# A change to a kernel

A Trainium2 kernel in Tile. Each change is traced through the code before it is run; then its result is given, and at the end why.

## The inputs

From the reference program:

~~~python
D_MODEL = 1024
BATCH = 1
SEQ = 2048
DEPTH = 2
N_MIXERS = 3
BLOCK = 128
NORM_EPS = 1e-6
SB_HEADS = 16
SB_HEAD_DIM = 64
SB_WIDTH = SB_HEADS * SB_HEAD_DIM
MLA_HEADS = 8
MLA_NOPE_DIM = 128
MLA_ROPE_DIM = 64
MLA_QK_DIM = MLA_NOPE_DIM + MLA_ROPE_DIM
MLA_V_DIM = 128
MLA_Q_RANK = 256
MLA_KV_RANK = 128
MLA_WIDTH = MLA_HEADS * MLA_V_DIM
ROPE_THETA = 10000.0
SWA_HEADS = 16
SWA_KV_HEADS = 4
SWA_GROUP = SWA_HEADS // SWA_KV_HEADS
SWA_HEAD_DIM = 64
SWA_WINDOW = 128
SWA_WIDTH = SWA_HEADS * SWA_HEAD_DIM
kernel_name = 'hybrid_sb_mla_swa_gated_trunk'
_drawn_inputs = setup_inputs
def setup_inputs(seed: int = 0) -> dict:
    key = jax.random.key(seed)
    ks = jax.random.split(key, 24)
    sb_in = 4 * SB_WIDTH
    mla_in = MLA_Q_RANK + MLA_KV_RANK + MLA_ROPE_DIM + MLA_WIDTH
    swa_in = SWA_WIDTH + 2 * SWA_KV_HEADS * SWA_HEAD_DIM + SWA_WIDTH
    return {
        'x': jax.random.normal(ks[0], (BATCH, SEQ, D_MODEL), jnp.float32),
        'l0_norm': _gain(ks[1], D_MODEL),
        'l0_w_in': _dense(ks[2], D_MODEL, sb_in),
        'l0_w_out': _dense(ks[3], SB_WIDTH, D_MODEL),
        'l1_norm': _gain(ks[4], D_MODEL),
        'l1_w_in': _dense(ks[5], D_MODEL, mla_in),
        'l1_q_a_norm': _gain(ks[6], MLA_Q_RANK),
        'l1_w_uq': _dense(ks[7], MLA_Q_RANK, MLA_HEADS * MLA_QK_DIM),
        'l1_kv_a_norm': _gain(ks[8], MLA_KV_RANK),
        'l1_w_ukv': _dense(ks[9], MLA_KV_RANK, MLA_HEADS * (MLA_NOPE_DIM + MLA_V_DIM)),
        'l1_q_head_norm': _gain(ks[10], MLA_QK_DIM),
        'l1_k_head_norm': _gain(ks[11], MLA_QK_DIM),
        'l1_w_out': _dense(ks[12], MLA_WIDTH, D_MODEL),
        'l2_norm': _gain(ks[13], D_MODEL),
        'l2_w_in': _dense(ks[14], D_MODEL, swa_in),
        'l2_q_head_norm': _gain(ks[15], SWA_HEAD_DIM),
        'l2_k_head_norm': _gain(ks[16], SWA_HEAD_DIM),
        'l2_sinks': 0.5 * jax.random.normal(ks[17], (SWA_HEADS,), jnp.float32),
        'l2_w_out': _dense(ks[18], SWA_WIDTH, D_MODEL),
        'l3_norm': _gain(ks[19], D_MODEL),
        'l3_w_in': _dense(ks[20], D_MODEL, sb_in),
        'l3_w_out': _dense(ks[21], SB_WIDTH, D_MODEL),
    }
def setup_inputs(seed=0):
    import zlib
    import numpy as np
    out = dict(_drawn_inputs(seed))
    spreads = {}
    factors = {'l0_norm': 4.636,
     'l1_norm': 8.0,
     'l1_q_a_norm': 8.0,
     'l1_kv_a_norm': 8.0,
     'l1_q_head_norm': 8.0,
     'l1_k_head_norm': 8.0}
    for name, (base, spread) in spreads.items():
        noise = np.random.default_rng([zlib.crc32(name.encode()), seed]).standard_normal(out[name].shape)
        drawn = base * np.exp(spread * noise) if base else spread * noise
        out[name] = __import__('jax').numpy.asarray(drawn.astype(out[name].dtype))
    for name, factor in factors.items():
        out[name] = (out[name] * factor).astype(out[name].dtype)
    return out
~~~

## The kernel

This version passes the check below.

~~~python
import math
from contextlib import ExitStack, contextmanager
import numpy as np
import concourse.bass as bass
import concourse.tile as tile
from concourse import mybir
from concourse._compat import with_exitstack
from concourse.masks import make_identity
F32 = mybir.dt.float32
F32R = mybir.dt.float32r
BF16 = mybir.dt.bfloat16
AF = mybir.ActivationFunctionType
ALU = mybir.AluOpType
AX = mybir.AxisListType
PSUM = bass.MemoryType.PSUM
DRAM = bass.MemoryType.DRAM
P = 128
D = 1024
KD = D // P
EPS = 1e-6
NEG = -1.0e30
G = 512
HP0 = 8
H1 = 8
QK1 = 192
class Ref:
    def __init__(self, buf, box, chain=()):
        self.buf, self.box, self.chain = buf, box, chain
    def _with(self, f):
        return Ref(self.buf, self.box, self.chain + (f,))
    def __getitem__(self, idx):
        return self._with(lambda a: a[idx])
    def bitcast(self, dt):
        return self._with(lambda a: a.bitcast(dt))
    def rearrange(self, *args, **kw):
        return self._with(lambda a: a.rearrange(*args, **kw))
    def unsqueeze(self, n):
        return self._with(lambda a: a.unsqueeze(n))
    def broadcast_to(self, shape):
        return self._with(lambda a: a.broadcast_to(shape))
    def resolve(self):
        a = self.buf.tile
        for f in self.chain:
            a = f(a)
        return a
class Buf:
    def __init__(self, shape, ring=None, make=None, tile=None):
        self.shape, self.ring, self.make, self.tile = shape, ring, make, tile
        self.writes, self.reads = [], []
        self.left, self.end = 0, 0.0
    def __getitem__(self, idx):
        idx = idx if isinstance(idx, tuple) else (idx,)
        box = []
        for d, n in enumerate(self.shape):
            i = idx[d] if d < len(idx) else slice(None)
            box.append((i, i + 1) if isinstance(i, int) else i.indices(n)[:2])
        return Ref(self, box, (lambda a: a[idx],))
    def all(self):
        return Ref(self, [(0, n) for n in self.shape])
class Pool:
    def __init__(self, open_, after=(), below=()):
        self.open_, self.after, self.below = open_, after, below
        self.rings, self.left, self.end, self.guard, self.pool = {}, 0, 0.0, None, None
    def tile(self, shape, dt, tag, bufs=1, spare=None):
        if tag not in self.rings:
            self.rings[tag] = Ring(self, bufs, spare)
        ring = self.rings[tag]
        b = Buf(shape, ring, lambda: self.pool.tile(shape, dt, tag=tag, name=tag, bufs=ring.bufs))
        ring.queue.append(b)
        return b
    def ready(self):
        return self.pool is not None or all(p.left == 0 for p in self.after)
    def start(self):
        return max([p.end for p in self.after], default=0.0) if self.pool is None else 0.0
    def enter(self):
        if self.pool is None:
            for p in self.below:
                p.enter()
            for p in self.after:
                if p.guard is not None:
                    p.guard.__exit__(None, None, None)
                    p.guard = None
            self.guard = self.open_()
            self.pool = self.guard.__enter__()
class Ring:
    def __init__(self, pool, bufs, spare):
        self.pool, self.bufs, self.spare = pool, bufs, spare
        self.queue, self.at, self.free = [], 0, [0.0] * bufs
class Op:
    __slots__ = ("eng", "dur", "calls", "deps", "succ", "prio", "ready", "bufs", "idx", "lat")
class Sched:
    LAT = {"pe": 120.0, "act": 120.0, "dve": 180.0, "pool": 150.0, "sp": 2000.0}
    WINDOW = 6000
    def __init__(self):
        self.ops, self.cur, self.pools = [], None, []
    def pool(self, open_, after=(), below=()):
        p = Pool(open_, after, below)
        self.pools.append(p)
        return p
    def add(self, eng, dur, call, outs, ins):
        op = self.cur
        if not isinstance(op, Op):
            op = Op()
            op.eng, op.dur, op.calls, op.deps, op.succ, op.bufs = eng, 0.0, [], set(), [], []
            op.idx = op.prio = len(self.ops)
            op.ready = 0.0
            op.lat = self.LAT[eng]
            self.ops.append(op)
            if self.cur is not None:
                self.cur = op
        op.dur += dur
        op.calls.append(call)
        for refs, write in ((ins, False), (outs, True)):
            for r in refs:
                b = r.buf
                hit = lambda box: all(x0 < y1 and y0 < x1 for (x0, x1), (y0, y1) in zip(box, r.box))
                for box, o in b.writes:
                    if o is not op and hit(box):
                        op.deps.add(o)
                if write:
                    for box, o in b.reads:
                        if o is not op and hit(box):
                            op.deps.add(o)
                if b.ring is not None and b not in op.bufs:
                    op.bufs.append(b)
                    b.left += 1
                    b.ring.pool.left += 1
                (b.writes if write else b.reads).append((r.box, op))
        return op
    @contextmanager
    def group(self):
        self.cur = False
        yield
        self.cur = None
    def spread(self, a, b, lo, hi):
        for i in range(a, b):
            self.ops[i].prio = lo + (i - a + 0.5) / max(b - a, 1) * (hi - lo)
    def issue(self):
        ops = self.ops
        count = {}
        for op in ops:
            count[op] = len(op.deps)
            for d in op.deps:
                d.succ.append(op)
        free = {e: 0.0 for e in self.LAT}
        bus = 0.0
        avail = {e: [] for e in self.LAT}
        held = [op for op in ops if not count[op]]
        done, first, seen = set(), 0, 0
        held.reverse()
        later = []
        while first < len(ops):
            limit = first + self.WINDOW
            while held and held[-1].idx < limit:
                op = held.pop()
                avail[op.eng].append(op)
            if later:
                rest = []
                for op in later:
                    if op.idx < limit:
                        avail[op.eng].append(op)
                    else:
                        rest.append(op)
                later = rest
            best = None
            for e, ready in avail.items():
                pick = None
                for op in ready:
                    t = max(free[e], op.ready)
                    ok = True
                    new = [b for b in op.bufs if b.tile is None]
                    for b in new:
                        r = b.ring
                        m = sum(c.ring is r for c in new)
                        head = any(b is c for c in r.queue[r.at:r.at + m])
                        need = m if head or r.spare is None else m + r.spare
                        if not ((head or r.spare is not None) and len(r.free) >= need and r.pool.ready()):
                            ok = False
                            break
                        t = max(t, sorted(r.free)[m - 1], r.pool.start())
                    if not ok:
                        continue
                    key = (max(t, free[e] + 30.0), op.prio)
                    if pick is None or key < pick[0]:
                        pick = (key, t, op)
                if pick is not None and (best is None or pick[1] < best[1]):
                    best = pick
            if best is None:
                raise RuntimeError("no instruction can be issued")
            _, t, op = best
            avail[op.eng].remove(op)
            for b in op.bufs:
                if b.tile is not None:
                    continue
                r = b.ring
                r.free.remove(min(r.free))
                r.pool.enter()
                b.tile = b.make()
                while r.at < len(r.queue) and r.queue[r.at].tile is not None:
                    r.at += 1
            for c in op.calls:
                c()
            if op.eng == "sp":
                bus = max(bus, t) + op.dur
                free["sp"] = max(t + 475.0, bus - 2000.0)
                end = bus
            else:
                end = free[op.eng] = t + op.dur
            fin = end + op.lat
            for b in op.bufs:
                b.left -= 1
                b.end = max(b.end, fin)
                b.ring.pool.left -= 1
                b.ring.pool.end = max(b.ring.pool.end, t)
                if b.left == 0:
                    b.ring.free.append(b.end)
            for s in op.succ:
                count[s] -= 1
                s.ready = max(s.ready, fin)
                if not count[s]:
                    later.append(s)
            done.add(op)
            while first < len(ops) and ops[first] in done:
                first += 1
        for p in reversed(self.pools):
            if p.guard is not None:
                p.guard.__exit__(None, None, None)
                p.guard = None
def R(x):
    if isinstance(x, Buf):
        return x.tile
    return x.resolve() if isinstance(x, Ref) else x
def refs(*xs):
    return [x.all() if isinstance(x, Buf) else x for x in xs if isinstance(x, (Buf, Ref))]
class Chip:
    def __init__(self, nc, sched):
        self.nc, self.s = nc, sched
        self.eng = {"dve": nc.vector, "pool": nc.gpsimd}
    def mm(self, out, l, r, start, stop, n=G):
        self.s.add("pe", max(n / 2.4, 107.0) + 3.0,
                   lambda: self.nc.tensor.matmul(R(out), lhsT=R(l), rhs=R(r), start=start, stop=stop),
                   refs(out), refs(l, r))
    def turn(self, out, src, ident):
        self.s.add("pe", 109.0, lambda: self.nc.tensor.transpose(R(out), R(src), R(ident)), refs(out), refs(src, ident))
    def act(self, out, src, func, n=G, bias=None, scale=None, accum=None):
        def call():
            kw = {}
            if bias is not None:
                kw["bias"] = R(bias)
            if scale is not None:
                kw["scale"] = R(scale)
            if accum is not None:
                kw["accum_out"] = R(accum)
            self.nc.scalar.activation(R(out), R(src), func, **kw)
        extra = len(refs(bias, scale)) + (accum is not None)
        self.s.add("act", 60.0 + 0.833 * n + 93.0 * extra, call, refs(out, accum), refs(src, bias, scale))
    def tt(self, eng, out, a, b, op, n=G):
        ns = 70.0 + 1.045 * n if eng == "dve" else 155.0 + 2.1 * n
        self.s.add(eng, ns, lambda: self.eng[eng].tensor_tensor(out=R(out), in0=R(a), in1=R(b), op=op),
                   refs(out), refs(a, b))
    def pow(self, out, a, b, n):
        self.s.add("pool", 300.0 + 165.0 * n,
                   lambda: self.nc.gpsimd.tensor_tensor(out=R(out), in0=R(a), in1=R(b), op=ALU.pow),
                   refs(out), refs(a, b))
    def ts(self, eng, out, a, s1, s2, op0=ALU.mult, op1=ALU.mult, n=G):
        ns = 60.0 + 0.6 * n if eng == "dve" else 90.0 + 1.3 * n
        self.s.add(eng, ns, lambda: self.eng[eng].tensor_scalar(out=R(out), in0=R(a), scalar1=R(s1), scalar2=R(s2),
                                                                op0=op0, op1=op1),
                   refs(out), refs(a, s1, s2))
    def stt(self, out, a, s, b, op0, op1, n=G, accum=None):
        def call():
            kw = {} if accum is None else {"accum_out": R(accum)}
            self.nc.vector.scalar_tensor_tensor(out=R(out), in0=R(a), scalar=R(s), in1=R(b), op0=op0, op1=op1, **kw)
        self.s.add("dve", 130.0 + 1.045 * n, call, refs(out, accum), refs(a, s, b))
    def scan(self, out, a, b, init, n=G):
        self.s.add("dve", 90.0 + 2.1 * n,
                   lambda: self.nc.vector.tensor_tensor_scan(R(out), R(a), R(b), initial=R(init), op0=ALU.mult,
                                                             op1=ALU.bypass),
                   refs(out), refs(a, b, init))
    def reduce(self, out, src, op, n=G, negate=False):
        kw = {"negate": True} if negate else {}
        self.s.add("dve", 75.0 + 1.03 * n,
                   lambda: self.nc.vector.tensor_reduce(out=R(out), in_=R(src), axis=AX.X, op=op, **kw),
                   refs(out), refs(src))
    def recip(self, out, src):
        self.s.add("dve", 80.0, lambda: self.nc.vector.reciprocal(R(out), R(src)), refs(out), refs(src))
    def copy(self, eng, out, src, n=G):
        ns = 70.0 + 1.045 * n if eng == "dve" else 120.0 + 3.3 * n
        self.s.add(eng, ns, lambda: self.eng[eng].tensor_copy(R(out), R(src)), refs(out), refs(src))
    def fill(self, out, v):
        self.s.add("pool", 40.0, lambda: self.nc.gpsimd.memset(R(out), v), refs(out), [])
    def dma(self, out, src, kb):
        self.s.add("sp", kb * 1024 / 360.0 + 100.0, lambda: self.nc.sync.dma_start(out=R(out), in_=R(src)),
                   refs(out), refs(src))
HLS = ((0, 0), (0, 1), (1, 0))
@with_exitstack
def trunk(ctx: ExitStack, tc: tile.TileContext, x, w0, wo0, g0, g1, wlat, wgate, gqa, gkva,
          wuq, wukv, gqn, gkn, gqp, gkp, cosd, sins, wo1, out):
    nc = tc.nc
    S = x.shape[0]
    NT = S // P
    NG = S // G
    ctx.enter_context(tc.manual_schedule())
    sched = Sched()
    C = Chip(nc, sched)
    def sb(name, side="left", after=(), below=()):
        return sched.pool(lambda: tc.tile_pool(name=name, bufs=1, side=side, reuse_waits="tile"), after, below)
    const = sb("const")
    ps = sched.pool(lambda: tc.tile_pool(name="ps", bufs=1, space=PSUM))
    dram = ctx.enter_context(tc.tile_pool(name="dram", bufs=1, space=DRAM))
    def scratch(shape, name):
        return Buf(shape, tile=dram.tile(shape, F32, name=name))
    def bank(tag):
        bufs, spare = {"z": (3, None), "t": (2, 1), "av": (1, None), "pj": (2, 1)}[tag]
        return ps.tile([P, G], F32, tag, bufs, spare)
    xn_d = scratch([NG, KD, P, 2, G], "xn_d")
    y_d = scratch([NG, P, HP0, 2, G], "y_d")
    x1_d = scratch([NT, P, D], "x1_d")
    g1_d = scratch([NG, 8, P, G], "g1_d")
    c_d = scratch([NG, P, 3, 2, G], "c_d")
    y1_d = scratch([NG, P, H1, 2, G], "y1_d")
    ident = const.tile([P, P], F32, "ident")
    identb = const.tile([P, P], BF16, "identb")
    sched.add("pool", 1000.0, lambda: make_identity(nc, R(ident)), refs(ident), [])
    C.copy("dve", identb, ident, P)
    mtmp = const.tile([P, P], F32, "mtmp")
    masks = []
    for m, base in enumerate((-1, 0)):
        mask = const.tile([P, P], BF16, f"mask{m}")
        C.fill(mtmp, 0.0)
        sched.add("pool", 300.0,
                  lambda base=base: nc.gpsimd.affine_select(out=R(mtmp), in_=R(mtmp), compare_op=ALU.is_ge, fill=NEG,
                                                            base=base, pattern=[[-1, P]], channel_multiplier=1),
                  refs(mtmp), refs(mtmp))
        C.copy("dve", mask, mtmp, P)
        masks.append(mask)
    half = const.tile([P, 8], F32, "half")
    C.fill(half, -0.5)
    gsb0 = const.tile([P, KD], F32, "gsb0")
    gsb1 = const.tile([P, KD], F32, "gsb1")
    def split(hi, lo, src, n=G, gain=None):
        C.act(hi, src, AF.Copy, n, scale=gain)
        if gain is None:
            C.tt("dve", lo, src, hi.bitcast(F32), ALU.subtract, n)
        else:
            C.stt(lo, src, gain, hi.bitcast(F32), ALU.mult, ALU.subtract, n)
    def split_sb(hi, lo, src, n, eng="pool"):
        C.act(hi, src, AF.Copy, n)
        C.tt(eng, lo, src, hi.bitcast(F32), ALU.subtract, n)
    def rstd(pl, ss, n, dim, name):
        v = pl.tile([P, n], F32, name + "v", 2)
        C.ts("pool", v, ss, 1.0 / dim, EPS, ALU.mult, ALU.add, n)
        r = pl.tile([P, n], F32, name + "r", 2)
        C.pow(r, v, half[:, :n], n)
        return r
    def norm_scale(pl, xts, jtag, jbufs, mixed=False):
        for i in range(4):
            ss = pl.tile([P, 1], F32, "nss", 4)
            junk = pl.tile([P, D], BF16, jtag, jbufs)
            if mixed and i % 2:
                C.stt(junk, xts[i], 1.0, xts[i], ALU.mult, ALU.mult, D, accum=ss)
            else:
                C.act(junk, xts[i], AF.Square, D, accum=ss)
            r = rstd(pl, ss, 1, D, "n")
            if mixed and i % 2:
                C.ts("dve", xts[i], xts[i], r, 1.0, n=D)
            elif mixed:
                C.act(xts[i], xts[i], AF.Copy, D, scale=r)
            else:
                C.ts("pool", xts[i], xts[i], r, 1.0, n=D)
    def norm_turn(xts, gain, dst, j, tag):
        for k in range(KD):
            tb = bank(tag)
            with sched.group():
                for i in range(4):
                    C.turn(tb[:, i * P:(i + 1) * P], xts[i][:, k * P:(k + 1) * P], ident)
            t = dst(k)
            split(t[:, 0, :], t[:, 1, :], tb, gain=gain[:, k:k + 1])
            C.dma(xn_d[j, k], t.all().bitcast(F32), 512)
    def unit(acc, w, xk, n=G, after=None):
        for k in range(KD):
            with sched.group():
                for m, (a, b) in enumerate(HLS):
                    C.mm(acc, w(a, k), xk(k, b), k == 0 and m == 0, k == KD - 1 and m == 2, n)
            if after:
                after(k)
    pw = sb("pw", "right")
    pk = sb("pk", below=(const,))
    pa = sb("pa", below=(pk,))
    XB = KD + 2
    ws, kv, xq, cur = {}, {}, {}, {}
    def load_w(hp, u):
        w = pw.tile([P, 2, KD, P], F32R, "w", 4)
        for k in range(0, KD, 2):
            raw = pw.tile([P, 2, P], F32, "wraw", 4)
            C.dma(raw, w0[hp, u, :, k:k + 2, :], 128)
            split_sb(w[:, 0, k:k + 2], w[:, 1, k:k + 2], raw, 2 * P)
        ws[hp, u] = w
    def xn_tile():
        return pw.tile([P, 2, G], F32R, "xn", XB)
    def load_xn(hp, j, k):
        t = xn_tile()
        C.dma(t.all().bitcast(F32), xn_d[j, k], 512)
        xq[hp, j, k] = t
    def load_x(j):
        if j < 2:
            xt = pa.tile([P, 4, D], F32, "at", 2)
            xts = [xt[:, i, :] for i in range(4)]
        else:
            xts = [pk.tile([P, D], F32, ("ks", "vv")[i % 2], 5).all() for i in range(4)]
        for i in range(4):
            C.dma(xts[i], x[(4 * j + i) * P:(4 * j + i + 1) * P, :], 512)
        return xts
    def xn_dst(j):
        def dst(k):
            xq[0, j, k] = xn_tile()
            return xq[0, j, k]
        return dst
    stages = [(hp, j) for hp in range(HP0) for j in range(NG)]
    def proj0(n):
        hp, j = stages[n]
        nxt = stages[n + 1] if n + 1 < len(stages) else None
        def mul(u, after=None):
            acc = bank("pj")
            w = ws[hp, u]
            unit(acc, lambda a, k: w[:, a, k, :], lambda k, b: xq[hp, j, k][:, b, :], after=after)
            if j == NG - 1 and hp + 1 < HP0:
                load_w(hp + 1, u)
            return acc
        acc = mul(0)
        qd = pk.tile([P, 2, 2, G], F32R, "qd", 2)
        for h in range(2):
            lo_, hi_ = slice(64 * h, 64 * h + 64), slice(64 - 64 * h, 128 - 64 * h)
            split(qd[lo_, h, 0, :], qd[lo_, h, 1, :], acc[lo_, :])
            C.dma(qd[hi_, h].bitcast(F32), qd[lo_, h].bitcast(F32), 256)
        acc = mul(1)
        ks = pk.tile([P, 2, G], F32R, "ks", 5)
        for h in range(2):
            lo_, hi_ = slice(64 * h, 64 * h + 64), slice(64 - 64 * h, 128 - 64 * h)
            split(ks[lo_, h, :], ks[hi_, h, :], acc[lo_, :])
        acc = mul(2)
        vt = pa.tile([P, G], F32, "tmp", 2)
        C.act(vt, acc, AF.Copy)
        tb = bank("pj")
        with sched.group():
            for c in range(4):
                C.turn(tb[:, c * P:(c + 1) * P], vt[:, c * P:(c + 1) * P], ident)
        vv = pk.tile([P, 4, 4, 64], F32R, "vv", 5)
        tv = tb.all().rearrange("p (c h d) -> p c h d", c=4, h=2)
        split(vv[:, :, 0::3, :], vv[:, :, 1:3, :], tv)
        def ahead(k):
            if nxt and nxt[0] > 0:
                if k == 0:
                    for e in range(XB - KD):
                        load_xn(*nxt, e)
                if k + XB - KD < KD:
                    load_xn(*nxt, k + XB - KD)
        acc = mul(3, ahead)
        sg = pa.tile([P, G], F32, "tmp", 2)
        C.act(sg, acc, AF.Sigmoid)
        gt = pa.tile([P, G], F32, "gt", 2)
        C.tt("dve", gt, acc, sg, ALU.mult)
        kv[hp, j] = (ks, vv)
        cur[hp, j] = (qd, gt)
    def attn0(hp, j):
        qd, gt = cur[hp, j]
        y = pa.tile([P, G], F32, "y")
        for h in range(2):
            av = bank("av")
            prev = {}
            for g in range(j, -1, -1):
                ks, vv = kv[hp, g]
                diag = g == j
                at = pa.tile([P, 2, 4, G], F32R, "at", 2)
                for rt in range(4):
                    W = (rt + 1) * P if diag else G
                    z = bank("z")
                    with sched.group():
                        for l in range(2):
                            C.mm(z[:, :W], qd[:, h, l, rt * P:(rt + 1) * P], ks[:, h, :W], l == 0,
                                 l == 1 and not diag, W)
                        if diag:
                            C.mm(z[:, W - P:W], identb, masks[0], False, True, P)
                    a = pa.tile([P, G], F32, "a", 5)
                    C.act(a[:, :W], z[:, :W], AF.Sigmoid, W, scale=0.125)
                    C.act(z[:, :W], z[:, :W], AF.Sigmoid, W, scale=-0.125)
                    pp = pa.tile([P, G + 8], F32, "pp", 3)
                    C.scan(pp[:, 0:W][:, ::-1], z[:, 0:W][:, ::-1], a[:, 0:W][:, ::-1], 1.0 if diag else prev[rt].all(), W)
                    if diag:
                        C.fill(pp[:, W:W + 1], 1.0)
                    else:
                        C.copy("pool", pp[:, W:W + 1], prev[rt], 1)
                    C.tt("pool", a[:, :W], a[:, :W], pp[:, 1:W + 1], ALU.mult, W)
                    if g > 0:
                        prev[rt] = pa.tile([P, 1], F32, "cy", 8)
                        C.copy("pool", prev[rt], pp[:, 0:1], 1)
                    tb = bank("t")
                    n = W // P
                    with sched.group():
                        for c in range(n):
                            C.turn(tb[:, c * P:(c + 1) * P], a[:, c * P:(c + 1) * P], ident)
                    tv = tb[:, :W].rearrange("p (c t) -> p c t", t=P)
                    split(at[:, 0, 0:n, rt * P:(rt + 1) * P], at[:, 1, 0:n, rt * P:(rt + 1) * P], tv, W)
                for c in range(4):
                    t0 = c * P if diag else 0
                    with sched.group():
                        for l in range(2):
                            C.mm(av[:, t0:G], vv[:, c, 2 * h:2 * h + 2, :], at[:, l, c, t0:G],
                                 diag and c == 0 and l == 0, g == 0 and c == 3 and l == 1, G - t0)
            a_, b_ = slice(64 * h, 64 * h + 64), slice(64 - 64 * h, 128 - 64 * h)
            C.act(y[a_, :], av[b_, :], AF.Copy)
            C.tt("dve", y[a_, :], av[a_, :], y[a_, :], ALU.add)
        yh = pa.tile([P, 2, G], F32R, "yh")
        C.tt("dve", y, y, gt, ALU.mult)
        split_sb(yh[:, 0, :], yh[:, 1, :], y, G)
        C.dma(y_d[j, :, hp], yh.all().bitcast(F32), 512)
    x0 = load_x(0)
    load_w(0, 0)
    C.dma(gsb0, g0, 4)
    C.dma(gsb1, g1, 4)
    norm_scale(pa, x0, "tmp", 2, True)
    norm_turn(x0, gsb0, xn_dst(0), 0, "pj")
    load_w(0, 1)
    nextx = load_x(1) if NG > 1 else None
    for u in range(2, 4):
        load_w(0, u)
    if NG > 1:
        norm_scale(pa, nextx, "tmp", 2)
    proj0(0)
    pm = sb("pm", "right", (pw,))
    wo = {}
    def load_wo(pl, src, k0, k1, praw=None):
        for k in range(k0, k1):
            wo[k] = pl.tile([P, 2, D], F32R, "wo", k1 - k0)
            for n in range(2):
                raw = (praw or pl).tile([P, G], F32, "woraw", 2)
                cs = slice(n * G, (n + 1) * G)
                C.dma(raw, src[:, k, cs], 256)
                split_sb(wo[k][:, 0, cs], wo[k][:, 1, cs], raw, G, "dve" if n else "pool")
    def load_y(pl, yd, j, k, tag, bufs):
        t = pl.tile([P, 2, G], F32R, tag, bufs)
        C.dma(t.all().bitcast(F32), yd[j, :, k], 512)
        return t
    yts = {}
    for n, (hp, j) in enumerate(stages):
        a0 = len(sched.ops)
        attn0(hp, j)
        a1 = len(sched.ops)
        if n + 1 < len(stages):
            if hp == 0 and j + 1 < NG:
                norm_turn(nextx, gsb0, xn_dst(j + 1), j + 1, "pj")
            proj0(n + 1)
            if hp == 0 and j + 2 < NG:
                nextx = load_x(j + 2)
                norm_scale(pa, nextx, "tmp", 2)
        else:
            load_wo(pm, wo0, 0, 6)
            for k in range(KD):
                yts[0, k] = load_y(pm, y_d, 0, k, "y", KD)
        sched.spread(a1, len(sched.ops), a0, a1)
    def out_proj(i, yt, xt, after=None):
        acc = [bank("pj" if i % 2 == 0 else "z") for _ in range(2)]
        for k in range(KD):
            with sched.group():
                for a, b in HLS:
                    for n in range(2):
                        w = wo[k][b][n] if isinstance(wo[k], list) else wo[k][:, b, n * G:(n + 1) * G]
                        C.mm(acc[n], yt[k][:, a, i * P:(i + 1) * P], w,
                             k == 0 and a == 0 and b == 0, k == KD - 1 and a == 1)
            if after:
                after(k)
        for n in range(2):
            cs = slice(n * G, (n + 1) * G)
            C.tt("dve", xt[:, cs], acc[n], xt[:, cs], ALU.add)
    def rope(pl, src, c_, s_, n, name):
        t1 = pl.tile([P, n, 64], F32, name + "1", 2)
        t2 = pl.tile([P, n, 64], F32, name + "2", 2)
        C.tt("pool", t1, src, c_, ALU.mult, n * 64)
        for o in range(2):
            C.tt("pool", t2[:, :, 32 * o:32 * o + 32], src[:, :, 32 - 32 * o:64 - 32 * o],
                 s_[:, :, 32 * o:32 * o + 32], ALU.mult, n * 32)
        return t1, t2
    keep = sb("keep", after=(pa, pk))
    kper = keep.tile([P, NT, 64], F32, "kper")
    kss = keep.tile([P, NT], F32, "kss")
    cq = keep.tile([P, NT, 64], F32, "cq")
    sq = keep.tile([P, NT, 64], F32, "sq")
    gq_n = keep.tile([P, 1], F32, "gq_n")
    gk_n = keep.tile([P, 1], F32, "gk_n")
    gqk = keep.tile([P, 1], F32, "gqk")
    pb = sb("pb", after=(pa, pk), below=(keep,))
    pl = sb("pl", after=(pa, pk), below=(pb,))
    load_wo(pl, wo0, 6, KD, pm)
    wl = pb.tile([P, 2, KD, 448], F32R, "wl")
    gl = pb.tile([P, 3], F32, "gl")
    ck = pb.tile([P, NT, 64], F32, "ck")
    sk = pb.tile([P, NT, 64], F32, "sk")
    def prep():
        C.dma(gq_n, gqn, 1)
        C.dma(gk_n, gkn, 1)
        C.tt("dve", gqk, gq_n, gk_n, ALU.mult, 1)
        C.dma(gl[:, 0:2], gqa, 1)
        C.dma(gl[:, 2:3], gkva, 1)
        for k in range(KD):
            for n in range(2):
                raw = pl.tile([P, 224], F32, "wlraw", 2)
                cs = slice(224 * n, 224 * n + 224)
                C.dma(raw, wlat[:, k, cs], 112)
                split_sb(wl[:, 0, k, cs], wl[:, 1, k, cs], raw, 224)
    def prep_rope():
        for c_, s_, gp in ((cq, sq, gqp), (ck, sk, gkp)):
            gb = pb.tile([P, 1, 64], F32, "gb", 2)
            C.dma(gb[:, 0, :], gp[0:1, :].broadcast_to([P, 64]), 32)
            C.dma(c_, cosd, 512)
            C.dma(s_, sins, 512)
            C.tt("dve", c_, c_, gb.all().broadcast_to([P, NT, 64]), ALU.mult, NT * 64)
            for o in range(2):
                C.tt("dve", s_[:, :, 32 * o:32 * o + 32], s_[:, :, 32 * o:32 * o + 32],
                     gb[:, :, 32 - 32 * o:64 - 32 * o].broadcast_to([P, NT, 32]), ALU.mult, NT * 32)
    for j in range(NG):
        done = []
        for i in range(4):
            xt = pl.tile([P, D], F32, "xr", 6)
            t = 4 * j + i
            C.dma(xt, x[t * P:(t + 1) * P, :], 512)
            def ahead(k):
                if i == 3 and j + 1 < NG:
                    yts[j + 1, k] = load_y(pm, y_d, j + 1, k, "y", KD)
            out_proj(i, [yts[j, k] for k in range(KD)], xt, ahead)
            C.dma(x1_d[t], xt, 512)
            done.append(xt)
        norm_scale(pl, done, "junk", 1)
        norm_turn(done, gsb1, lambda k: pl.tile([P, 2, G], F32R, "xn1", 4), j, "t")
        if j == 0:
            prep()
        if j == min(1, NG - 1):
            prep_rope()
    pl2 = sb("pl2", "right", (pm,))
    pg = sb("pg", after=(pl,), below=(pb,))
    KB = KD + 2
    xk = {}
    def xkload(j, k):
        xk[j, k] = pb.tile([P, 2, G], F32R, "xk0", 3) if j == 0 and k < 3 else pl2.tile([P, 2, G], F32R, "xk", KB)
        C.dma(xk[j, k].all().bitcast(F32), xn_d[j, k], 512)
    for k in range(KD):
        xkload(0, k)
    wgs = []
    def load_wg():
        for u in range(8):
            w = pg.tile([P, 2, KD, P], F32R, "wgs", 7) if u else pl2.tile([P, 2, KD, P], F32R, "wgs0")
            for n in range(2):
                raw = pl2.tile([P, 4, P], F32, "wgraw", 3)
                ks_ = slice(4 * n, 4 * n + 4)
                C.dma(raw, wgate[u, :, ks_], 256)
                split_sb(w[:, 0, ks_], w[:, 1, ks_], raw, 4 * P, "dve" if n else "pool")
            wgs.append(w)
    for j in range(NG):
        ls = pl2.tile([P, 4, 448], F32, "ls")
        ss8 = pl2.tile([P, 2, 4], F32, "ss8", 2)
        for i in range(4):
            acc = bank("z")
            unit(acc[:, :448], lambda a, k: xk[j, k][:, a, i * P:(i + 1) * P], lambda k, b: wl[:, b, k, :], 448)
            C.act(ls[:, i, :], acc[:, :448], AF.Copy, 448)
            j1 = pl2.tile([P, 256], BF16, "j1", 2)
            C.act(j1, acc[:, 0:256], AF.Square, 256, accum=ss8[:, 0, i:i + 1])
            C.act(j1[:, 0:128], acc[:, 256:384], AF.Square, 128, accum=ss8[:, 1, i:i + 1])
            C.act(j1[:, 0:64], acc[:, 384:448], AF.Square, 64, accum=kss[:, 4 * j + i:4 * j + i + 1])
        C.ts("pool", ss8[:, 1, :], ss8[:, 1, :], 2.0, 0.0, ALU.mult, ALU.add, 4)
        r8 = rstd(pl2, ss8.all().rearrange("p a b -> p (a b)"), 8, 256, "l")
        t1, t2 = rope(pl2, ls[:, :, 384:448], ck[:, 4 * j:4 * j + 4, :], sk[:, 4 * j:4 * j + 4, :], 4, "rk")
        C.tt("pool", kper[:, 4 * j:4 * j + 4, :], t1, t2, ALU.add, 256)
        for i in range(4):
            for n, (c0, c1) in enumerate(((0, 256), (256, 384))):
                C.ts("pool", ls[:, i, c0:c1], ls[:, i, c0:c1], r8[:, 4 * n + i:4 * n + i + 1], 1.0, n=c1 - c0)
        if j == 0:
            load_wg()
        ct = pl2.tile([P, 3, 2, G], F32R, "ct")
        for m in range(3):
            tb = bank("t")
            with sched.group():
                for i in range(4):
                    C.turn(tb[:, i * P:(i + 1) * P], ls[:, i, m * P:(m + 1) * P], ident)
            split(ct[:, m, 0, :], ct[:, m, 1, :], tb, gain=gl[:, m:m + 1])
        C.dma(c_d[j], ct.all().bitcast(F32), 1536)
        for u in range(8):
            acc = bank("pj")
            def ahead(k):
                if u == 7 and j + 1 < NG:
                    xkload(j + 1, k)
            unit(acc, lambda a, k: wgs[u][:, a, k, :], lambda k, b: xk[j, k][:, b, :], after=ahead)
            sg = pl2.tile([P, G], F32, "sg", 2)
            C.act(sg, acc, AF.Sigmoid)
            C.tt("dve", sg, acc, sg, ALU.mult)
            C.dma(g1_d[j, u], sg, 256)
    ISQ = 1.0 / math.sqrt(QK1)
    SB = 22
    pw1 = sb("pw1", "right", (pl2,))
    pa1 = sb("pa1", after=(pg, pb))
    pk1 = sb("pk1", after=(pg, pb), below=(pa1,))
    wh, kv1, cur1 = {}, {}, {}
    stages = [(h, j) for h in range(H1) for j in range(NG)]
    def load_wh(h):
        rq_ = pw1.tile([P, 2, QK1], F32, "wuqr")
        C.dma(rq_, wuq[h], 192)
        wq = pw1.tile([P, 2, 2, QK1], F32R, "wuq", 2)
        split_sb(wq[:, 0], wq[:, 1], rq_, 384)
        rk_ = pw1.tile([P, 256], F32, "wukvr")
        C.dma(rk_, wukv[h], 128)
        wkv = pw1.tile([P, 2, 256], F32R, "wukv", 2)
        split_sb(wkv[:, 0], wkv[:, 1], rk_, 256)
        wh[h] = (wq, wkv)
    def proj1(n):
        h, j = stages[n]
        if j == 0:
            load_wh(h)
        wq, wkv = wh[h]
        c = pw1.tile([P, 3, 2, G], F32R, "c", 2)
        C.dma(c.all().bitcast(F32), c_d[j], 1536)
        qs = pa1.tile([P, 4, QK1], F32, "qs")
        kn = pa1.tile([P, 4, P], F32, "kn")
        ss8 = pa1.tile([P, 2, 4], F32, "s8", 2)
        vv = pk1.tile([P, 4, 2, P], F32R, "vv1", 6)
        for i in range(4):
            acc = bank("pj")
            t = slice(i * P, (i + 1) * P)
            with sched.group():
                for n_, (m, (a, b)) in enumerate([(m, ab) for m in range(2) for ab in HLS]):
                    C.mm(acc[:, 0:QK1], c[:, m, a, t], wq[:, b, m, :], n_ == 0, n_ == 5, QK1)
            with sched.group():
                for n_, (a, b) in enumerate(HLS):
                    C.mm(acc[:, QK1:448], c[:, 2, a, t], wkv[:, b, :], n_ == 0, n_ == 2, 256)
            j1 = pa1.tile([P, QK1], BF16, "j1", 2)
            C.act(j1, acc[:, 0:QK1], AF.Square, QK1, accum=ss8[:, 0, i:i + 1])
            C.act(j1[:, 0:P], acc[:, QK1:QK1 + P], AF.Square, P, accum=ss8[:, 1, i:i + 1])
            C.act(qs[:, i, :], acc[:, 0:QK1], AF.Copy, QK1)
            C.copy("dve", kn[:, i, :], acc[:, QK1:QK1 + P], P)
            split(vv[:, i, 0, :], vv[:, i, 1, :], acc[:, QK1 + P:448], P)
        C.tt("pool", ss8[:, 1, :], ss8[:, 1, :], kss[:, 4 * j:4 * j + 4], ALU.add, 4)
        r8 = rstd(pa1, ss8.all().rearrange("p a b -> p (a b)"), 8, QK1, "a")
        for i in range(4):
            C.ts("dve", qs[:, i, :], qs[:, i, :], r8[:, i:i + 1], ISQ, n=QK1)
        for i in range(4):
            C.ts("dve", kn[:, i, :], kn[:, i, :], r8[:, 4 + i:5 + i], 1.0, n=P)
        js = slice(4 * j, 4 * j + 4)
        t1, t2 = rope(pa1, qs[:, :, P:QK1], cq[:, js, :], sq[:, js, :], 4, "rq")
        qp = pa1.tile([P, 4, 2, 64], F32, "qp")
        kp = pa1.tile([P, 4, 2, 64], F32, "kp")
        for d in range(2):
            C.tt("pool", qp[:, :, d, :], t1, t2, ALU.add, 256)
        for d in range(2):
            C.tt("pool", kp[:, :, d, :], kper[:, js, :],
                 r8[:, 4:8].unsqueeze(2).broadcast_to([P, 4, 64]), ALU.mult, 256)
        qn = pk1.tile([P, 2, G], F32R, "qn", 2)
        qpt = pk1.tile([P, 2, G], F32R, "qpt", 2)
        knt = pk1.tile([P, 2, G], F32R, "knt", 5)
        kpt = pk1.tile([P, G], F32R, "kpt", 5)
        def tr(f):
            tb = bank("pj")
            with sched.group():
                for i in range(4):
                    C.turn(tb[:, i * P:(i + 1) * P], f(i), ident)
            return tb
        tb = tr(lambda i: qs[:, i, 0:P])
        split(qn[:, 0, :], qn[:, 1, :], tb)
        tb = tr(lambda i: kn[:, i, :])
        split(knt[:, 0, :], knt[:, 1, :], tb, gain=gqk)
        tb = tr(lambda i: qp[:, i].rearrange("p a b -> p (a b)"))
        split(qpt[:, 0, :], qpt[:, 1, :], tb)
        tb = tr(lambda i: kp[:, i].rearrange("p a b -> p (a b)"))
        C.act(kpt, tb, AF.Copy)
        C.tt("dve", kpt[64:128, :], tb[64:128, :], kpt[64:128, :].bitcast(F32), ALU.subtract)
        kv1[h, j] = (knt, kpt, vv)
        cur1[h, j] = (qn, qpt)
    def attn1(h, j):
        qn, qpt = cur1[h, j]
        st = {}
        for rt in range(4):
            t = slice(rt * P, (rt + 1) * P)
            nm = pa1.tile([P, 4], F32, "nm", 3)
            sm = pa1.tile([P, 4], F32, "sm", 3)
            for g in range(j + 1):
                knt, kpt, _ = kv1[h, g]
                diag = g == j
                W = (rt + 1) * P if diag else G
                z = bank("z")
                with sched.group():
                    C.mm(z[:, :W], qn[:, 0, t], knt[:, 0, :W], True, False, W)
                    C.mm(z[:, :W], qn[:, 0, t], knt[:, 1, :W], False, False, W)
                    C.mm(z[:, :W], qn[:, 1, t], knt[:, 0, :W], False, False, W)
                    C.mm(z[:, :W], qpt[:, 0, t], kpt[:, :W], False, False, W)
                    C.mm(z[:, :W], qpt[:, 1, t], kpt[:, :W], False, not diag, W)
                    if diag:
                        C.mm(z[:, W - P:W], identb, masks[1], False, True, P)
                C.reduce(nm[:, g:g + 1], z[:, :W], ALU.max, W, negate=True)
                s = pa1.tile([P, G], F32, "s", SB)
                C.act(s[:, :W], z[:, :W], AF.Exp, W, bias=nm[:, g:g + 1], accum=sm[:, g:g + 1])
                st[rt, g] = (s, W)
            ri = pa1.tile([P, 2], F32, "ri", 3)
            if j:
                c = pa1.tile([P, 4], F32, "c4", 3)
                C.reduce(ri[:, 0:1], nm[:, :j + 1], ALU.min, 4)
                C.act(c[:, :j + 1], nm[:, :j + 1], AF.Exp, 4, bias=ri[:, 0:1], scale=-1.0)
                C.stt(sm[:, :j + 1], c[:, :j + 1], 1.0, sm[:, :j + 1], ALU.mult, ALU.mult, 4, accum=ri[:, 0:1])
                C.recip(ri[:, 1:2], ri[:, 0:1])
            else:
                C.recip(ri[:, 1:2], sm[:, 0:1])
            for g in range(j + 1):
                s, W = st[rt, g]
                C.ts("pool", s[:, :W], s[:, :W], c[:, g:g + 1] if j else 1.0, ri[:, 1:2], n=W)
        g1t = pa1.tile([P, G], F32, "g1t", 2)
        C.dma(g1t, g1_d[j, h], 256)
        av = bank("av")
        for g in range(j + 1):
            vv = kv1[h, g][2]
            for c in range(4):
                r0 = c if g == j else 0
                t0 = r0 * P
                tb = bank("t")
                with sched.group():
                    for rt in range(r0, 4):
                        C.turn(tb[:, rt * P:(rt + 1) * P], st[rt, g][0][:, c * P:(c + 1) * P], ident)
                pt = pa1.tile([P, 2, G], F32R, "pt", 4)
                split(pt[:, 0, t0:G], pt[:, 1, t0:G], tb[:, t0:G], G - t0)
                with sched.group():
                    for n, (a, b) in enumerate(HLS):
                        C.mm(av[:, t0:G], vv[:, c, a, :], pt[:, b, t0:G], g == 0 and c == 0 and n == 0,
                             g == j and c == 3 and n == 2, G - t0)
        y = pa1.tile([P, G], F32, "y1")
        C.tt("dve", y, av, g1t, ALU.mult)
        yh = pa1.tile([P, 2, G], F32R, "yh1")
        split_sb(yh[:, 0, :], yh[:, 1, :], y, G)
        C.dma(y1_d[j, :, h], yh.all().bitcast(F32), 512)
    proj1(0)
    for n, (h, j) in enumerate(stages):
        if n + 1 < len(stages):
            proj1(n + 1)
        attn1(h, j)
    pf = sb("pf", "right", (pw1,))
    pfo = sb("pfo", after=(pk1,))
    yts = {}
    load_wo(pf, wo1, 0, 4)
    for k in range(4):
        yts[0, k] = load_y(pa1, y1_d, 0, k, "pt", 4)
    for k in range(4, KD):
        part = [[pa1.tile([P, G], F32R, "s", SB) for _ in range(2)] for _ in range(2)]
        for n in range(2):
            raw = pf.tile([P, G], F32, "woraw", 2)
            C.dma(raw, wo1[:, k, n * G:(n + 1) * G], 256)
            split_sb(part[0][n].all(), part[1][n].all(), raw, G, "dve" if n else "pool")
        wo[k] = part
    for k in range(4, KD):
        yts[0, k] = load_y(pfo, y1_d, 0, k, "y", 12)
    for j in range(NG):
        for i in range(4):
            t = 4 * j + i
            xt = pfo.tile([P, D], F32, "xr", 5)
            C.dma(xt, x1_d[t], 512)
            def ahead(k):
                if i == 1 and j + 1 < NG:
                    yts[j + 1, k] = load_y(pfo, y1_d, j + 1, k, "y", 12)
            out_proj(i, [yts[j, k] for k in range(KD)], xt, ahead)
            C.dma(out[t * P:(t + 1) * P, :], xt, 512)
    sched.issue()
def _arrays(inputs):
    a = {k: np.asarray(v) for k, v in inputs.items()}
    c = np.ascontiguousarray
    x = a["x"][0]
    S = x.shape[0]
    w0 = c(a["l0_w_in"].reshape(KD, P, 4, HP0, P).transpose(3, 2, 1, 0, 4))
    w1 = a["l1_w_in"].reshape(KD, P, 1472)
    half = 32
    inv = (np.float32(10000.0) ** (-np.arange(half, dtype=np.float32) / np.float32(half))).astype(np.float32)
    ang = np.arange(S, dtype=np.float32)[:, None] * inv[None, :]
    co, si = np.cos(ang), np.sin(ang)
    cosd = np.concatenate([co, co], axis=1).reshape(S // P, P, 64).transpose(1, 0, 2)
    sins = np.concatenate([-si, si], axis=1).reshape(S // P, P, 64).transpose(1, 0, 2)
    gq, gk = a["l1_q_head_norm"], a["l1_k_head_norm"]
    return {
        "x": c(x),
        "w0": w0,
        "wo0": c(a["l0_w_out"].reshape(KD, P, D).transpose(1, 0, 2)),
        "g0": c(a["l0_norm"].reshape(KD, P).T),
        "g1": c(a["l1_norm"].reshape(KD, P).T),
        "wlat": c(w1[:, :, :448].transpose(1, 0, 2)),
        "wgate": c(w1[:, :, 448:].reshape(KD, P, 8, P).transpose(2, 1, 0, 3)),
        "gqa": c(a["l1_q_a_norm"].reshape(2, P).T),
        "gkva": c(a["l1_kv_a_norm"].reshape(1, P).T),
        "wuq": c(a["l1_w_uq"].reshape(2, P, H1, QK1).transpose(2, 1, 0, 3)),
        "wukv": c(a["l1_w_ukv"].reshape(P, H1, 256).transpose(1, 0, 2)),
        "gqn": c(gq[:P].reshape(P, 1)),
        "gkn": c(gk[:P].reshape(P, 1)),
        "gqp": c(gq[P:].reshape(1, 64)),
        "gkp": c(gk[P:].reshape(1, 64)),
        "cosd": c(cosd.astype(np.float32)),
        "sins": c(sins.astype(np.float32)),
        "wo1": c(a["l1_w_out"].reshape(KD, P, D).transpose(1, 0, 2)),
    }
def kernel(**inputs):
    import concourse.bacc as _bacc
    from concourse.bass_utils import run_bass_kernel_spmd as _run
    nc = _bacc.Bacc("TRN2", target_bir_lowering=False, num_devices=1)
    arrays, args = {}, []
    for name, arr in _arrays(inputs).items():
        key = f"in_{name}_dram"
        arrays[key] = arr
        args.append(nc.dram_tensor(key, arr.shape, mybir.dt.from_np(arr.dtype), kind="ExternalInput").ap())
    S = arrays["in_x_dram"].shape[0]
    args.append(nc.dram_tensor("out_0_dram", (S, D), F32, kind="ExternalOutput").ap())
    with tile.TileContext(nc) as tc:
        trunk(tc, *args)
    r = _run(nc, [arrays], core_ids=[0])
    return r.results[0]["out_0_dram"].reshape(1, S, D)
~~~

## The check

Each version is built for the chip and then run in the instruction-level simulator with its race detector on. The run must end, and the outputs must be finite and agree with the reference within bounds. A version can fail by a data race, a semaphore race, a deadlock, NaN or inf, wrong values, a read of memory that it has not written, or a refusal by the build. The simulator fills memory that was never written with NaN and refuses most reads of bytes that still belong to an earlier tile. Tile gives a tile its slot at its first write; tiles of one tag take their slots in the order in which the code first writes them, while other ready work may be reordered; a deadlock over slots is found when the kernel is built.

## Change 1, to the kernel above

~~~diff
--- before.py
+++ after.py
@@ -637,10 +637,12 @@
             prep_rope()
     pl2 = sb("pl2", "right", (pm,))
     pg = sb("pg", after=(pl,), below=(pb,))
-    KB = KD + 2
     xk = {}
     def xkload(j, k):
-        xk[j, k] = pb.tile([P, 2, G], F32R, "xk0", 3) if j == 0 and k < 3 else pl2.tile([P, 2, G], F32R, "xk", KB)
+        if k < 3:
+            xk[j, k] = pb.tile([P, 2, G], F32R, "xk0", 3)
+        else:
+            xk[j, k] = (pg if j % 2 else pl2).tile([P, 2, G], F32R, "xk", KD - 3)
         C.dma(xk[j, k].all().bitcast(F32), xn_d[j, k], 512)
     for k in range(KD):
         xkload(0, k)
@@ -685,56 +687,86 @@
         for u in range(8):
             acc = bank("pj")
             def ahead(k):
-                if u == 7 and j + 1 < NG:
+                if j + 1 < NG and (u == 7 or u == 0) and (k < 3) == (u == 7):
                     xkload(j + 1, k)
             unit(acc, lambda a, k: wgs[u][:, a, k, :], lambda k, b: xk[j, k][:, b, :], after=ahead)
-            sg = pl2.tile([P, G], F32, "sg", 2)
+            sg = pg.tile([P, G], F32, "sg", 2)
             C.act(sg, acc, AF.Sigmoid)
             C.tt("dve", sg, acc, sg, ALU.mult)
             C.dma(g1_d[j, u], sg, 256)
     ISQ = 1.0 / math.sqrt(QK1)
     SB = 22
+    CKV = 1
     pw1 = sb("pw1", "right", (pl2,))
     pa1 = sb("pa1", after=(pg, pb))
     pk1 = sb("pk1", after=(pg, pb), below=(pa1,))
     wh, kv1, cur1 = {}, {}, {}
     stages = [(h, j) for h in range(H1) for j in range(NG)]
     def load_wh(h):
-        rq_ = pw1.tile([P, 2, QK1], F32, "wuqr")
-        C.dma(rq_, wuq[h], 192)
-        wq = pw1.tile([P, 2, 2, QK1], F32R, "wuq", 2)
-        split_sb(wq[:, 0], wq[:, 1], rq_, 384)
-        rk_ = pw1.tile([P, 256], F32, "wukvr")
-        C.dma(rk_, wukv[h], 128)
+        if h % 2 == 0:
+            wq = pw1.tile([P, 2, 2, 2 * QK1], F32R, "wuq")
+            for e in range(2):
+                raw = pw1.tile([P, 2, QK1], F32, "wuqr")
+                C.dma(raw, wuq[h + e], 192)
+                es = slice(e * QK1, (e + 1) * QK1)
+                split_sb(wq[:, 0, :, es], wq[:, 1, :, es], raw, 384)
+            wh["q"] = wq
+        raw = pw1.tile([P, 256], F32, "wukvr")
+        C.dma(raw, wukv[h], 128)
         wkv = pw1.tile([P, 2, 256], F32R, "wukv", 2)
-        split_sb(wkv[:, 0], wkv[:, 1], rk_, 256)
-        wh[h] = (wq, wkv)
+        split_sb(wkv[:, 0], wkv[:, 1], raw, 256)
+        wh["kv"] = wkv
+    def load_c(n):
+        h, j = stages[n]
+        if h % 2 == 0:
+            cqt = pw1.tile([P, 2, 2, G], F32R, "cqt")
+            C.dma(cqt.all().bitcast(F32), c_d[j, :, 0:2], 1024)
+            wh["cq"] = cqt
+        ckv = pw1.tile([P, 2, G], F32R, "ckv", CKV)
+        C.dma(ckv.all().bitcast(F32), c_d[j, :, 2], 512)
+        wh["ckv"] = ckv
+    qs1 = {}
     def proj1(n):
         h, j = stages[n]
         if j == 0:
             load_wh(h)
-        wq, wkv = wh[h]
-        c = pw1.tile([P, 3, 2, G], F32R, "c", 2)
-        C.dma(c.all().bitcast(F32), c_d[j], 1536)
-        qs = pa1.tile([P, 4, QK1], F32, "qs")
+        load_c(n)
+        wq, wkv = wh["q"], wh["kv"]
+        if h % 2 == 0:
+            for e in range(2):
+                qs1[h + e, j] = (pw1.tile([P, 4, QK1], F32, f"qs{e}", 1 + 3 * e),
+                                 pa1.tile([P, 2, 4], F32, f"s8{e}", 2 + 3 * e))
+        qs, ss8 = qs1[h, j]
         kn = pa1.tile([P, 4, P], F32, "kn")
-        ss8 = pa1.tile([P, 2, 4], F32, "s8", 2)
         vv = pk1.tile([P, 4, 2, P], F32R, "vv1", 6)
-        for i in range(4):
+        ckv = wh["ckv"]
+        for i2 in range(0, 4, 2):
             acc = bank("pj")
-            t = slice(i * P, (i + 1) * P)
-            with sched.group():
-                for n_, (m, (a, b)) in enumerate([(m, ab) for m in range(2) for ab in HLS]):
-                    C.mm(acc[:, 0:QK1], c[:, m, a, t], wq[:, b, m, :], n_ == 0, n_ == 5, QK1)
-            with sched.group():
-                for n_, (a, b) in enumerate(HLS):
-                    C.mm(acc[:, QK1:448], c[:, 2, a, t], wkv[:, b, :], n_ == 0, n_ == 2, 256)
-            j1 = pa1.tile([P, QK1], BF16, "j1", 2)
-            C.act(j1, acc[:, 0:QK1], AF.Square, QK1, accum=ss8[:, 0, i:i + 1])
-            C.act(j1[:, 0:P], acc[:, QK1:QK1 + P], AF.Square, P, accum=ss8[:, 1, i:i + 1])
-            C.act(qs[:, i, :], acc[:, 0:QK1], AF.Copy, QK1)
-            C.copy("dve", kn[:, i, :], acc[:, QK1:QK1 + P], P)
-            split(vv[:, i, 0, :], vv[:, i, 1, :], acc[:, QK1 + P:448], P)
+            for i in range(i2, i2 + 2):
+                t = slice(i * P, (i + 1) * P)
+                o = 256 * (i - i2)
+                with sched.group():
+                    for n_, (a, b) in enumerate(HLS):
+                        C.mm(acc[:, o:o + 256], ckv[:, a, t], wkv[:, b, :], n_ == 0, n_ == 2, 256)
+                j1 = pa1.tile([P, QK1], BF16, "j1", 2)
+                C.act(j1[:, 0:P], acc[:, o:o + P], AF.Square, P, accum=ss8[:, 1, i:i + 1])
+            av_ = acc.all().rearrange("p (i e d) -> p i e d", i=2, e=2)
+            C.copy("dve", kn[:, i2:i2 + 2, :], av_[:, :, 0, :], 256)
+            split(vv[:, i2:i2 + 2, 0, :], vv[:, i2:i2 + 2, 1, :], av_[:, :, 1, :], 256)
+        if h % 2 == 0:
+            cqt = wh["cq"]
+            for i in range(4):
+                acc = bank("pj")
+                t = slice(i * P, (i + 1) * P)
+                with sched.group():
+                    for n_, (m, (a, b)) in enumerate([(m, ab) for m in range(2) for ab in HLS]):
+                        C.mm(acc[:, 0:2 * QK1], cqt[:, m, a, t], wq[:, b, m, :], n_ == 0, n_ == 5, 2 * QK1)
+                for e in range(2):
+                    es = slice(e * QK1, (e + 1) * QK1)
+                    qs, ss8 = qs1[h + e, j]
+                    j1 = pa1.tile([P, QK1], BF16, "j1", 2)
+                    C.act(j1, acc[:, es], AF.Square, QK1, accum=ss8[:, 0, i:i + 1])
+                    C.act(qs[:, i, :], acc[:, es], AF.Copy, QK1)
         C.tt("pool", ss8[:, 1, :], ss8[:, 1, :], kss[:, 4 * j:4 * j + 4], ALU.add, 4)
         r8 = rstd(pa1, ss8.all().rearrange("p a b -> p (a b)"), 8, QK1, "a")
         for i in range(4):
~~~

### Trace

1. The hunks, in order.
   - `xkload`: k<3 goes to tag "xk0" (pb, 3 slots) for every j. k>=3 goes to tag "xk" (5 slots), in pl2 for even j and pg for odd j. `KB` is dropped.
   - `ahead` in the gate loop: k<3 is loaded at u==7, k>=3 at u==0. "sg" moves from pl2 to pg.
   - `load_wh`: "wuq" holds two heads (one slot), loaded on even h; "wukv" stays per head.
   - `load_c`: "cqt" on even h, "ckv" on every stage, one slot each.
   - `proj1`: `qs` and `ss8` become per-head tiles in `qs1`, tags qs0/qs1 (1 and 4 slots) and s80/s81 (2 and 5). Two kv blocks share a "pj" bank, and q for two heads fills 384 columns of another.

2. Are the new xk loads able to starve? At j=0 the prefill takes xk0 for k=0..2 and five pl2 slots for k=3..7. At u=0, xk[1,3..7] take five pg slots, which are empty. At u=7, xk[1,k] for k<3 needs the slot of xk[0,k], whose last reader is the u=7 matmul group for the same k, written just before `after(k)`. At j=1, u=0, xk[2,3..7] need the pl2 slots of j=0, whose readers ended at u=7 of j=0. At j=3, `j + 1 < NG` stops the loads. All eight k are covered, since `(k < 3) == (u == 7)` splits them without overlap.

3. Space in that phase: pl2 falls from 84160 to 59584 bytes (20480 of xk and 4096 of sg leave), and pg rises from 57344 to 81920. The two changes are both 24576, so the sum is unchanged.

4. Space in the attention phase, in bytes per partition with 32-byte padding.
   - pw1: wuq 6144, wuqr 1536, wukvr 1024, wukv 4096, cqt 8192, ckv 4096, qs0 3072, qs1 12288: 40448.
   - pa1: s80/s81 224, kn 2048, j1 768, the two rstd tags 128, rq1/rq2 4096, qp/kp 4096, nm/sm 192, s 45056, ri/c4 192, g1t 4096, pt 16384, y1 2048, yh1 4096: 83424.
   - pk1: vv1 24576, qn and qpt 16384, knt 20480, kpt 10240: 71680.
   - keep 12448, const 1888.
   The total is 209888, and the Trainium skill's SBUF page gives about 208 KiB usable. It fits by about 2,900 bytes.

5. Weight and c tiles: for h=0, `raw` "wuqr" is loaded twice through one slot, each load followed by its split, which frees it. `wq[:, b, m, :]` is 384 columns, both halves written by e=0 and e=1. At h=1, `wh["q"]` and the `qs1` entries still name the tiles from h=0, and `cqt` is not read. At h=2, j=0, the single "wuq" slot is freed by the matmuls of h=0, j=3, which come earlier. `c_d[j, :, 2]` is [P,2,G], matching ckv. No cycle appears here.

6. Bank use in the kv loop: i=0 writes columns 0:256, i=1 writes 256:512. Does the second start flag destroy the first group? The Trainium skill's PSUM page says that the first-matmul flag clears bits over the bank, not data, and group i=0 is complete by then, so its sums remain. The ScalarE Square of columns 0:128 could meet TensorE writing 256:512 of the same bank. Tile's bank tracking serializes two engines in one bank of a tensor, so that pair is ordered. The rearrange `(i e d)` with e=2, d=128 gives kn at e=0 and v at e=1, which agrees with wukv's 128+128 columns. The reads by VectorE have one PSUM input each.

7. Who writes the statistics? At h=0, j=0: `qs1[0,0]` = (qs0, s80) and `qs1[1,0]` = (qs1, s81). `qs, ss8 = qs1[h, j]` binds ss8 to s80. The kv loop's `accum=ss8[:, 1, i:i + 1]` fills s80[:,1,0..3]. In the q loop, e=0 fills s80[:,0,i], and e=1 fills s81[:,0,i]. Nothing at this stage writes s81[:,1,:].

8. Which tile do the names hold after that loop? The line `qs, ss8 = qs1[h + e, j]` sits inside `for e in range(2)` in the same function body, so it rebinds the outer names. Trips: i=0,e=0 gives (qs0, s80); i=0,e=1 gives (qs1, s81); a middle trip, i=2,e=0, returns to s80; the last, i=3,e=1, leaves (qs1, s81). No later line restores `qs1[h, j]`.

9. The next line is `C.tt("pool", ss8[:, 1, :], ss8[:, 1, :], kss[...], ALU.add, 4)`. With ss8 = s81 it reads s81[:,1,0:4]. Could an earlier write cover it? The only writers of row 1 are the kv Squares, which for s81 run in `proj1` of h=1, j=0, four stages later. The scheduler's boxes find no write of row 1, so no dependency delays the read past one. s81 got its slot through the row 0 accumulations; row 1 is 16 bytes within the same slot that this tile has not written. pa1 opens after pg and pb close, so those addresses may hold what earlier pools left; otherwise they were never written.

10. Consequences further on, were the read to go through: rstd would be taken from s81, and `C.ts("dve", qs[:, i, :], ...)` would scale head 1's q for head 0, then head 1 would scale the same tile again. Head 0's qs0 is never read. Those would be wrong values, but they come after the Pool add. For odd h the branch is skipped, so the names stay right there.

11. Weighing: prefetch, space, banks and rings close. The read of s81[:,1,:] at stage (0,0) happens on every schedule, before any output depends on the wrong q. The forecast is a refused read of bytes that this tile has not written; NaN flowing onward is the less likely way of reporting it.

Verdict before the run: it reads memory that it has not written, or goes out of bounds (chance of passing: 2 in 100).

### Result

The version read memory that it had not written, or went out of bounds.

~~~text
RuntimeError: Attempt to read data for sbuf tensor s81_22235 (id: 2926) accessed memory that's potentially conflicting with
  - wl_19146 (line 68, id: 2628)
~~~

## Trying a fix

Steps 8 and 9 found it: `s81_22235` is the tile left under `ss8`, and the unwritten row 1 lies on bytes of `wl_19146`, a `pb` tile. The q loop needs its own names, so that `qs` and `ss8` stay `qs1[h, j]`.

~~~diff
--- before.py
+++ after.py
@@ -764,8 +764,8 @@
                 for e in range(2):
                     es = slice(e * QK1, (e + 1) * QK1)
-                    qs, ss8 = qs1[h + e, j]
+                    qe, se = qs1[h + e, j]
                     j1 = pa1.tile([P, QK1], BF16, "j1", 2)
-                    C.act(j1, acc[:, es], AF.Square, QK1, accum=ss8[:, 0, i:i + 1])
-                    C.act(qs[:, i, :], acc[:, es], AF.Copy, QK1)
+                    C.act(j1, acc[:, es], AF.Square, QK1, accum=se[:, 0, i:i + 1])
+                    C.act(qe[:, i, :], acc[:, es], AF.Copy, QK1)
         C.tt("pool", ss8[:, 1, :], ss8[:, 1, :], kss[:, 4 * j:4 * j + 4], ALU.add, 4)
         r8 = rstd(pa1, ss8.all().rearrange("p a b -> p (a b)"), 8, QK1, "a")
~~~

For even `h` the Pool add now reads s80, with row 1 from the kv loop and row 0 from the q loop. For odd `h`, s81 has row 0 from the previous head and row 1 from its own stage. Slots hold: four waiting qs1 tiles fit 4 slots, and s81 has 5. No bytes are added to the 209888. The remaining risk is a second fault in the rings or prefetch that the refused read hid. Chance of passing: 88 in 100.

The patched version passed the check.

The run confirms that the names were the whole of the fault the check could see: the patched version passed, though it was not run on a chip. The patch cures it, adds no ordering, and keeps the shared q weights, the paired kv blocks and the new prefetch. The pass covers those hunks together; none was tested alone. In `proj1` the printed code shows no second loop that rebinds `qs` or `ss8`.

## Why change 1 failed

The rule comes from the check's text: most reads of bytes that still belong to an earlier tile are refused, as this one was. Rows 0 and 1 of `ss8` are different bytes, so writing row 0 does not write row 1. Before the change `proj1` bound `qs` and `ss8` once, to fresh tiles, and filled both rows before the Pool add. By the code a chip would be harmed too: even heads would use the odd head's q and k statistics taken from leftover bytes (not run).

The trace in hindsight. The forecast was right, by the right cause. Step 8 decided it by running the inner loop to i=3, e=1; step 9 took it to the unwritten row. The space sums of steps 3 and 4 (84160, 59584, 81920, 209888) recount correctly. Two statements are false: step 7, "Nothing at this stage writes s81[:,1,:]", and step 9, "The only writers of row 1 are the kv Squares". The Pool add writes row 1 in place, since `ss8[:, 1, :]` is also its output, which after the rebinding is `s81`. That write follows its own read, so the finding stands. Step 9's "s81 got its slot through the row 0 accumulations" is not shown either: the boxes of row 0 and row 1 are disjoint, so `add` in `Sched` puts no edge between those Squares and the Pool add, which may be issued first and take the slot itself. Row 1 is unwritten at its read in either order. The first result settles step 9's doubt over the old contents: they belonged to an earlier pool's tile. The pass of the patched version bears out step 11's view that prefetch, space, banks and rings close.

To carry over. When a change adds an inner loop inside a function that already holds tiles in local names, check whether the loop rebinds those names. Follow the last trip's binding to each later use, and check that every part read there was written in that tile before the read.
